# A change to a kernel

A Trainium2 kernel in raw Bass. Each change is traced through the code before it is run; then its result is given, and at the end why.

## The inputs

From the reference program:

~~~python
D_MODEL = 2048
BATCH = 1
SEQ = 128
DEPTH = 1
DEC_BATCH = 1
DEC_SEQ = 256
PAST_LEN = 128
GRID_W = 64
N_HEADS = 16
N_KV_HEADS = 4
HEAD_DIM = D_MODEL // N_HEADS
Q_WIDTH = N_HEADS * HEAD_DIM
KV_WIDTH = N_KV_HEADS * HEAD_DIM
HY_WIDTH = D_MODEL // 2
HY_SHORT_K = 3
HY_EMB_DIM = 33
HY_FILTER_HIDDEN = 64
HY_FAST_DECAY = 0.3
HY_SLOW_DECAY = 1.5
HY_DECAY_TARGET = 1e-2
N_BRANCH = 2
IN_WIDTH = Q_WIDTH + 2 * KV_WIDTH + 3 * HY_WIDTH + N_BRANCH * D_MODEL
N_EXPERTS = 16
EXPERT_FF = D_MODEL // 2
CAPACITY_FACTOR = 2
Q_BLOCK = 128
ROPE_THETA = 10000.0
NORM_EPS = 1e-6
kernel_name = 'hybrid_diffusion_attn_hyena_ec_step'
~~~

The reference program's inputs, by name, type and shape:

~~~text
x_prompt: float32 [1, 128, 2048]
x_sample: float32 [1, 256, 2048]
cache_k_ctx: float32 [1, 1, 128, 4, 128]
cache_v_ctx: float32 [1, 1, 128, 4, 128]
c: float32 [1, 2048]
c_ctx: float32 [2048]
w_ada: float32 [1, 2048, 12288]
b_ada: float32 [1, 12288]
g_pre_mix: float32 [1, 2048]
g_post_mix: float32 [1, 2048]
g_pre_ffn: float32 [1, 2048]
g_post_ffn: float32 [1, 2048]
w_in: float32 [1, 2048, 10240]
q_norm_g: float32 [1, 128]
k_norm_g: float32 [1, 128]
w_attn_o: float32 [1, 2048, 2048]
hy_conv_w: float32 [1, 3, 3072]
hy_conv_b: float32 [1, 3072]
hy_f1_w: float32 [1, 33, 64]
hy_f1_b: float32 [1, 64]
hy_sin_freq: float32 [1, 64]
hy_f2_w: float32 [1, 64, 64]
hy_f2_b: float32 [1, 64]
hy_f3_w: float32 [1, 64, 2048]
hy_skip: float32 [1, 1024]
w_hy_o: float32 [1, 1024, 2048]
w_out: float32 [1, 2048, 2048]
w_router: float32 [1, 2048, 16]
w_exp_gate: float32 [1, 16, 2048, 1024]
w_exp_up: float32 [1, 16, 2048, 1024]
w_exp_down: float32 [1, 16, 1024, 2048]
~~~

## The kernel

This version passes the check below. Parts that the changes do not touch are left out, as marked.

~~~python
from contextlib import ExitStack
import math
import numpy as np
import concourse.bass as bass
from concourse import mybir
F32 = mybir.dt.float32
ALU = mybir.AluOpType
ACT = mybir.ActivationFunctionType
AX_X = mybir.AxisListType.X
ds = bass.ds
P = 128
D = 2048
KT = D // P
NC_ = 512
HK = 8
TC, TL = 128, 256
T = TC + TL
TH = T // 2
MT = T // P
# ... lines 20 to 28 left out
NE = 16
FF = D // 2
# ... lines 31 to 43 left out
PIECES, RELEASES = 24, 21
# ... lines 45 to 53 left out
def build(nc, x_prompt, x_sample, cache_k, cache_v, cols, w_ada, w_in, qk_g, w_attn_o, f1_w, f_vec, f2_w,
# ... lines 55 to 57 left out
    with ctx:
# ... lines 59 to 62 left out
        def view(t, off, *dims):
            n = int(np.prod(dims))
            v = t[:, off:off + n]
            if len(dims) == 1:
                return v
            names = "abcd"[:len(dims)]
            return v.rearrange(f"p ({' '.join(names)}) -> p {' '.join(names)}",
                               **{k: d for k, d in zip(names[1:], dims[1:])})
        ring_t = sb("ring", 4 * HK * NC_)
        RA, RB, RC = sb("RA", MT * D), sb("RB", MT * D), sb("RC", MT * D)
        RE, RF, RG = sb("RE", 2 * MT * D), sb("RF", 3072), sb("RG", 2048)
# ... lines 74 to 76 left out
        XX = sb("XX", 3840)
        ring = view(ring_t, 0, 4, HK, NC_)
# ... lines 79 to 86 stand in the diff
        sel16 = KC[:, N_COLS + T_SEL16:N_COLS + T_SEL16 + 16]
        slot_no = KC[:, N_COLS + T_SLOT:N_COLS + T_SLOT + 32]
# ... lines 89 to 92 left out
        kT = view(RA, 0, NKV, T + PAST)
        prob, probT = view(RA, 2048, 2 * 384 + TC), view(RA, 2944, 896)
# ... lines 95 to 102 stand in the diff
        fwd_l, fwd_c = view(RC, 3072, 2, 2, TL), view(RC, 4096, 2, TC)
# ... lines 104 to 110 stand in the diff
        f1 = view(RE, 10240, P)
        f2 = view(RE, 10368, P)
        zf = view(RE, 11264, T)
        fv = view(RE, 11776, 3)
        hyT = view(RE, 0, 3 * HYT, T)
        first_a, first_b = view(RC, 0, 6, NC_), view(RF, 0, 2, NC_)
        first_c = view(RE, 9216, 4, NC_)
        uN = view(RE, 9216, MT, HYW)
        kN, vN = view(RE, 3072, MT, KVW), view(RE, 4608, MT, KVW)
        q_at = ((RF, 0), (RE, 6144), (RE, 7680), (RE, 9216))
# ... lines 121 to 129 stand in the diff
        ones2 = view(RE, 2 * D, P)
        f_g = view(RE, 2 * D + P, MT, D)
        sq_scr = view(RF, 0, D)
        t_a, t_b = view(RF, 1536, NC_), view(RF, 2048, NC_)
        gain_b = view(RF, 2560, 2, HD)
        sig_a, y_a = [view(RA, 5760, T), view(RE, 11776, T)], [view(XX, 3072, T), view(XX, 3456, T)]
        h_s1, h_s2, h_s4 = view(XX, 0, HK, TH), view(XX, 1536, HK, TH), view(RA, 4224, HK, TH)
        f_s3, f_s4 = view(RC, 0, HK, TH), view(RC, 1536, HK, TH)
        f_w1, f_w2 = view(RF, 0, HK, P), view(RF, 1024, HK, P)
        y_f = [view(XX, 3072, 2, T), view(RE, 11264, 2, T)]
# ... lines 140 to 189 left out
        B_T, B_TR1 = (0, 1, 6, 7), (4, 5, 7)
        B_DOWN = ((2, 3), (0, 1), (2, 3), (0, 1))
        A0, A1 = (3, 5), (4, 0)
        MODS_AT = 384
        def bank(b, n=512, off=0, p0=0, p1=P):
            return PS[p0:p1, b, off:off + n]
        landed = [sem(f"landed{j}") for j in range(4)]
        blocks_used = sem("blocks_used")
        out_copied, out_added = sem("out_copied"), sem("out_added")
        hy_tile, qkv_tile, wo_tile = (sem(n) for n in ("hy_tile", "qkv_tile", "wo_tile"))
        unit, unit_read, unit_added, unit_weights, mixed = (
            sem(n) for n in ("unit", "unit_read", "unit_added", "unit_weights", "mixed"))
        piece_in = [sem(f"piece_in{j}") for j in range(12)]
        piece_used, gu_done, down_done = sem("piece_used"), sem("gu_done"), sem("down_done")
# ... lines 204 to 227 left out
        wo_mul, diag_ready, g_bc, g_used = (
            sem(n) for n in ("wo_mul", "diag_ready", "g_bc", "g_used"))
# ... lines 230 to 232 left out
        lg_mm, lg_cp, lg_nat, lg_sub, lg_exp, aff_ready, aff_tr, v_ready, v_tr, sel_ready, sel2_ready = (
            sem(n) for n in ("lg_mm", "lg_cp", "lg_nat", "lg_sub", "lg_exp", "aff_ready", "aff_tr",
# ... lines 235 to 250 left out
        N_GA = N_GH + 20
        N_WO = N_GA + 24
        N_EX = N_WO + 8
# ... lines 254 to 263 left out
        def arrived(n):
            return 16 * (n // 4) + (0, 16, -16, -16)[n % 4] - (32 if n % 4 >= 2 and n >= N_GH else 0)
# ... lines 266 to 283 left out
        def unit_at(which, p, j):
            return HEAD_UNITS.index((which, p, j)) + 1
        def sum_at(which, p, c):
            return HEAD_SUMS.index((which, p, c)) + 1
        def by_unit(n):
            return N_GH <= n < N_GA and not from_ada(n) or N_WO <= n < N_WO + 6
        def last_unit(n):
            if n >= N_WO:
                return unit_at("out", (n - N_WO) // 2, 6 if n % 2 else 4)
            c, r = (n - N_GH) // 5, (n - N_GH) % 5
            return unit_at("proj", 2 * c + 1, 6) if r == 3 else unit_at("gate", 2 * c + r // 2, 6)
        def by_pe(n):
            return 4 * B_HY + 2 + sum(not from_ada(i) and not by_unit(i) for i in range(N_QKV, n + 1))
        def by_dve(n):
            return 8 + sum(from_ada(i) and not no_load(i) for i in range(N_QKV, n + 1))
# ... lines 299 to 310 stand in the diff
                return len(mine) + q // 8 + 1
            g = e * PIECES + q
            other = [h for h in mine if home_of(*divmod(h, PIECES)) != home_of(e, q) and g < h < g + 3]
            return sum(h <= max([g] + other) for h in mine)
        def behind(e, q):
            g = e * PIECES + q
            for d in range(g - 1, -1, -1):
                if home_of(*divmod(d, PIECES)) == home_of(e, q):
                    return divmod(d, PIECES)
# ... lines 320 to 325 left out
        def _(sp):
            def turn(b, parts):
                for j, (w, h, c) in enumerate(parts):
                    if b is not None:
                        sp.wait_ge(blocks_used, b * 4 + (j - 3))
                    sp.dma_start(ring[:, j], block(w, h, c)).then_inc(landed[j], 16)
# ... lines 332 to 343 left out
            for t, c in enumerate((0, 4)):
                for j in range(4):
                    if t:
                        sp.wait_ge(blocks_used, j + 1)
                    sp.dma_start(quarters[:, j], w_ada[j * NC_:(j + 1) * NC_, c * NC_:(c + 2) * NC_]
                                 .rearrange("(k p) n -> p k n", p=P)).then_inc(landed[j], 16)
# ... lines 350 to 356 left out
            sp.wait_ge(blocks_used, 4 * B_HY - 2)
            sp.dma_start(ring[:, 1, 0:4, :], rows_of_first(12, 16)).then_inc(landed[1], 16)
            def hyena_pair(s):
                if s == 2:
                    sp.wait_ge(blocks_used, 4 * B_HY - 3)
                elif s == 3:
                    sp.wait_ge(blocks_used, 4 * B_HY + 2)
                else:
                    sp.wait_ge(unit, unit_at("hyena", s - 2, 6))
                sp.dma_start(wide[:, s % 2], columns_of(w_in, 6 + s // 2, s % 2)).then_inc(landed[s % 2], 16)
            def hyena_ada(b, h):
                if b == 8:
                    sp.wait_ge(blocks_used, 4 * B_HY - 1 + h)
                else:
                    sp.wait_ge(ada_used, 2 * (b - 9) + h + 1)
                sp.dma_start(ring[:, 2 + h], block(w_ada, h, b)).then_inc(landed[2 + h], 16)
# ... lines 373 to 390 left out
            def slot_free(n):
                if N_QKV <= n < N_QKV + 2:
                    sp.wait_ge(unit, unit_at("hyena", 10 + n - N_QKV, 6))
                elif n < N_QKV + 4:
                    sp.wait_ge(ada_used, 7 + n - (N_QKV + 2))
                elif from_ada(n - 4):
                    sp.wait_ge(ada_used, by_dve(n - 4))
                elif n - 4 == N_WO + 6:
                    sp.wait_ge(blocks_used, by_pe(N_WO - 1) + 1)
                elif n - 4 == N_WO + 7:
                    sp.wait_ge(wo_tile, 4)
                elif by_unit(n - 4):
                    sp.wait_ge(unit, last_unit(n - 4))
                else:
                    sp.wait_ge(blocks_used, by_pe(n - 4))
            def half_block(n, w, h, c):
                slot_free(n)
                sp.dma_start(ring[:, n % 4], block(w, h, c)).then_inc(landed[n % 4], 16)
            def two_tiles(n, w, c, s):
                slot_free(n)
                sp.dma_start(wide[:, n % 4], columns_of(w, c, s)).then_inc(landed[n % 4], 16)
# ... lines 412 to 435 left out
            for c in range(4):
                two_tiles(N_GH + 5 * c, w_in, 16 + c, 0)
                half_block(N_GH + 5 * c + 1, w_ada, 0, 16 + c)
                half_block(N_GH + 5 * c + 3, w_hy_o, 0, c)
                two_tiles(N_GH + 5 * c + 2, w_in, 16 + c, 1)
                half_block(N_GH + 5 * c + 4, w_ada, 1, 16 + c)
            for p in range(8):
# ... lines 443 to 451 stand in the diff
                return w_down[ds(e * FF + k * P, P), :]
            def down_quarter(e, c, r):
                rows = e * FF + r * NC_
                return w_down[rows:rows + NC_, c * NC_:(c + 1) * NC_].rearrange("(k p) n -> p k n", p=P)
            def piece_free(e, q):
                if q < 14:
                    sp.wait_ge(piece_used, e * RELEASES + 2 * (q // 2 + 1))
                elif q < 16:
                    sp.wait_ge(gu_done, 2 * e + 2)
                elif q < 23:
                    sp.wait_ge(piece_used, e * RELEASES + 14 + (q - 15))
                else:
# ... lines 464 to 488 stand in the diff
                    if q < 7:
                        sp.wait_ge(piece_used, e * RELEASES + (q - 6))
                    elif q == 7:
                        sp.wait_ge(down_done, e * 2)
                    elif q < 22:
                        sp.wait_ge(piece_used, e * RELEASES + (q - q % 2 - 6))
                    else:
                        sp.wait_ge(gu_done, e * 2 + 2)
                    load_piece(e, q, q % 8)
            def last_two():
                e = NE - 2
                base = e * RELEASES
                for q in range(2 * PIECES):
                    if q < 7:
                        sp.wait_ge(piece_used, base + (q - 6))
                    elif q == 7:
                        sp.wait_ge(down_done, 2 * e)
                    elif q < 22:
                        sp.wait_ge(piece_used, base + (q - q % 2 - 6))
                    elif q < 24:
                        sp.wait_ge(gu_done, 2 * e + 2)
                    elif q < 38:
                        sp.wait_ge(piece_used, base + 14 + (q - q % 2 - 22))
                    elif q < 40:
                        sp.wait_ge(gu_done, 2 * e + 4)
                    elif q % 2 == 0:
                        sp.wait_ge(piece_used, base + 28 + ((q - 40) // 2 + 1))
                    else:
                        sp.wait_ge(down_done, 2 * e + ((q - 40) // 2 + 1))
                    slot = pieces[:, q % 8, :]
                    if q < 32:
                        sp.dma_start(slot, gate_piece(w_up if q % 2 else w_gate, e + q // 16, q % 16 // 2))\
                            .then_inc(piece_in[q % 8], 16)
# ... lines 522 to 527 stand in the diff
            with sp.Fori(3, NE - 2) as e:
                expert(e)
            last_two()
# ... lines 531 to 536 left out
        def _(pe):
            mm, trp = nc.tensor.matmul, nc.tensor.transpose
            def ada(b, j):
                pe.wait_ge(landed[j], b * 16 + 16)
# ... lines 541 to 544 left out
                last.then_inc(blocks_used, 1)
            def ada_quarter(t, j):
                pe.wait_ge(landed[j], t * 16 + 16)
# ... lines 548 to 551 left out
                last.then_inc(blocks_used, 1)
# ... lines 553 to 559 left out
            def ada_sums(b, acc=acc_c, to=None):
                pe.wait_ge(acc_ready, b - 7)
                for j in range(4):
                    last = mm(bank(7, 2, to + 2 * j) if to else PS[:, 6, ds(b * 8 + 2 * j, 2)], acc[0][:, paired(j)], halves, start=True, stop=True)
                last.then_inc(cols_done, 1)
            def block_in(n):
                pe.wait_ge(landed[n % 4], arrived(n))
# ... lines 567 to 578 left out
            def tokens(n, b0, lhs, free, free_at, done, then):
                for h in range(2):
                    block_in(n + h)
                    for m in range(MT):
# ... lines 583 to 588 left out
                        if m == MT - 1:
                            last.then_inc(blocks_used, 1)
# ... lines 591 to 874 left out
            def bank_read(which, p, j):
                if j >= 2:
                    pe.wait_ge(unit_read, unit_at(which, p, j - 2))
                elif p > 0:
                    pe.wait_ge(unit_read, unit_at(which, p - 1, 6 - j))
            def weights_of(p):
                return early_w if p < 3 else late_w
            def gate_units(p, j0, j1):
                n, w = gate_at(p), weights_of(p)
                for j in range(j0, j1):
# ... lines 885 to 906 left out
                    last.then_inc(unit, 1)
            def proj_units(p, j0, j1):
# ... lines 909 to 911 left out
                for j in range(j0, j1):
# ... lines 913 to 931 left out
                    last.then_inc(unit, 1)
            pe.wait_ge(qkv_raw, 18)
            for t in range(KT):
# ... lines 935 to 942 stand in the diff
                    ada_sums(15)
# ... lines 944 to 949 stand in the diff
                if t < KT - 1:
                    queries(t + 1)
# ... lines 952 to 960 left out
            pe.wait_ge(unit_read, unit_at("gate", KT // 2 - 1, 6))
            def gate_pair(p):
# ... lines 963 to 966 left out
                product(b0, quarter(n, 0, 0), lambda k: hT[:, k, 0:TH], True).then_inc(g_unit, 1)
                if p > 0:
                    pe.wait_ge(g_added, 3 * p)
                product(b1, quarter(n, 1, 0), lambda k: hT[:, HK + k, 0:TH], True).then_inc(g_unit, 1)
# ... lines 971 to 978 left out
                product(b0, quarter(n, 0, 1), lambda k: hT[:, k, TH:T], False).then_inc(g_unit, 1)
# ... lines 980 to 983 left out
                product(b0, lambda k: g_w4[:, k, :], lambda k: hT[:, HK + k, TH:T], False).then_inc(blocks_used, 1)
            def head(k):
                return qN[k // 4][:, k % 4, :, :].rearrange("p m d -> p (m d)")
            def proj_pair(p):
# ... lines 988 to 1010 left out
                product(b0, lambda k: p_w4[:, k, :], lambda k: head(HK + k)[:, TH:T], False).then_inc(blocks_used, 1)
# ... lines 1012 to 1021 left out
            def tile_columns(i):
                m = TILES[i]
                for c in range(4):
# ... lines 1025 to 1029 left out
                    for j in range(4):
                        last = trp(bank(B_T[c], P, j * P), res[:, m, paired(4 * c + j)], ident)
                    last.then_inc(tr2, 1)
            def tile_logits(i):
                m = TILES[i]
                pe.wait_ge(tr2_a, min(4 * i + 4, 10))
                if i == 2:
                    pe.wait_ge(tr2_v, 2)
# ... lines 1038 to 1044 stand in the diff
                block_in(n)
                if q == 0:
                    pe.wait_ge(mixed, KT + HK * (h + 1))
                elif h == 0 and q >= 2:
                    pe.wait_ge(wo_mul, 4 * (q - 2) + 1)
# ... lines 1050 to 1054 left out
                elif q == 3:
                    last.then_inc(blocks_used, 1)
            def out_units(q, j0, j1):
                n, b0, b1 = N_WO + 2 * q, 0 if q == 3 else 4, 1 if q == 3 else 5
                wa, wb = ring[:, n % 4], ring[:, (n + 1) % 4]
                lo, hi = slice(0, 2 * P), slice(2 * P, NC_)
                def part(b, x, w, start):
                    for k in range(HK):
                        last = mm(bank(b, 2 * P), x(k), w(k), start=start and k == 0, stop=k == HK - 1,
                                  skip_group_check=not start)
                    return last
                for j in range(j0, j1):
                    if j == 0:
                        if 0 < q < 3:
                            pe.wait_ge(wo_mul, 4 * q)
                        elif q == 3:
                            block_in(n)
                        last = part(b0, lambda k: mixT[:, k, P:2 * P], lambda k: wa[:, k, lo], True)
                    elif j == 1:
                        if 0 < q < 3:
                            pe.wait_ge(out_added, 3 * q)
                        elif q == 3:
                            block_in(n + 1)
                        last = part(b1, lambda k: mixT[:, HK + k, P:2 * P], lambda k: wb[:, k, lo], True)
                    elif j == 2:
                        pe.wait_ge(forms, 5)
                        pe.wait_ge(unit_weights, IN_OUT + 3 * q + 1)
                        pe.wait_ge(out_copied, 3 * q + 1)
                        last = part(b0, lambda k: w_s2[:, k, :], lambda k: w_t2[:, k, :], False)
                    elif j == 3:
                        pe.wait_ge(out_added, 3 * q + 1)
                        last = part(b1, lambda k: w_s1[:, k, :], lambda k: w_t1[:, k, :], True)
                    elif j == 4:
                        pe.wait_ge(unit_weights, IN_OUT + 3 * q + 2)
                        pe.wait_ge(out_copied, 3 * q + 2)
                        last = part(b0, lambda k: mixT[:, k, 2 * P:T],
                                    (lambda k: w_t3[:, k, :]) if q == 3 else (lambda k: wa[:, k, hi]), False)
                    elif j == 5:
                        pe.wait_ge(out_copied, 3 * q + 3)
                        last = part(b1, lambda k: w_s4[:, k, :], lambda k: wb[:, k, hi], False)
                    else:
                        pe.wait_ge(unit_weights, IN_OUT + 3 * q + 3)
                        pe.wait_ge(out_added, 3 * q + 2)
                        last = part(b0, lambda k: mixT[:, HK + k, 2 * P:T],
                                    (lambda k: w_t2[:, k, :]) if q == 3 else (lambda k: wb[:, k, lo]), False)
                    last.then_inc(unit, 1)
            for q in range(3):
                context_half(q, 0)
# ... lines 1103 to 1115 stand in the diff
            out_units(3, 0, 7)
            context_half(3, 0)
# ... lines 1118 to 1169 left out
            def scatter(pair, i, m, t):
                if m == 0:
                    pe.wait_ge(e_yc, pair * 4 + (i + 3))
                for u in range(2):
                    n = 2 * t + u
                    pe.wait_ge(e_acc, pair * 12 + (n + 1))
                    mm(bank(4 + n % 3), s_cur[0:64 + SLOTS, m * P:(m + 1) * P],
                       ye[0:64 + SLOTS, 2 * i + u, :], start=True, stop=True).then_inc(e_sc, 1)
            def expert(e, pair=None, turn=None, at=3, rest=None, gates=False):
                first = at == 0
                def beside(t):
                    if pair is not None:
                        scatter(pair, t // MT, t % MT, t)
# ... lines 1183 to 1189 stand in the diff
                    pe.wait_ge(sc_st, pair + 1)
                if gates:
                    pe.wait_ge(e_yc, 2 * e)
                for i in range(KT // 2):
# ... lines 1194 to 1210 left out
                    if i < KT // 2 - 1:
                        last.then_inc(piece_used, 2)
# ... lines 1213 to 1236 left out
                for k in range(HK):
# ... lines 1238 to 1245 left out
                    if k < HK - 1:
                        last.then_inc(piece_used, 1)
# ... lines 1248 to 1257 left out
            expert(NE - 4, pair=NE // 2 - 3)
            expert(NE - 3, turn=NE // 2 - 2, gates=True)
            def last_two():
                e, pair = NE - 2, NE // 2 - 1
                def landing(q):
                    pe.wait_ge(piece_in[q % 8], (e - 3) * 48 + 16 * (loads_of(3, 0) + q // 8))
                def gate_up(d, beside):
                    pe.wait_ge(xe_st, e + d)
                    for i in range(KT // 2):
                        q = 16 * d + 2 * i
                        landing(q)
                        landing(q + 1)
                        for k in range(2):
                            kk = 2 * i + k
                            for n in range(2):
                                for u in range(2):
                                    last = mm(bank(n, p0=64 * u, p1=64 * u + SLOTS), x_cur[:, kk, :],
                                              pieces[:, (q + u) % 8, k * FF + n * NC_:k * FF + (n + 1) * NC_],
# ... lines 1276 to 1278 left out
                        if i < KT // 2 - 1:
                            last.then_inc(piece_used, 2)
# ... lines 1281 to 1299 left out
                def down_part(c, d, r):
# ... lines 1301 to 1310 left out
                    elif c < 2:
                        last.then_inc(piece_used, 1)
# ... lines 1313 to 1339 left out
        def _(act):
# ... lines 1341 to 1400 left out
            def read_units(which, p, j0, j1):
# ... lines 1402 to 1407 left out
                to = (dst[0][:, 0:TH], x[0], dst[1][:, 0:TH], dst[1][:, TH:T], x[1], x[2], dst[0][:, TH:T])
# ... lines 1409 to 1526 left out
            def gate_quarters(p):
# ... lines 1528 to 1539 left out
                act.wait_ge(blocks_used, by_pe(n))
                A(sig_a[0][:, TH:T], bank(b0, TH), ACT.Tanh, scale=0.5).then_inc(g_copied, 1)
            def proj_quarters(p):
# ... lines 1543 to 1549 left out
                act.wait_ge(blocks_used, by_pe(n))
# ... lines 1551 to 1564 left out
                A(sq_scr, res[:, m, :], ACT.Square, accum_out=ss_r[:, m:m + 1]).then_inc(sumsq_r, 1)
                act.drain()
            def columns_copy(i, parts):
# ... lines 1568 to 1574 stand in the diff
                act.drain()
            def context_squares(q):
                act.wait_ge(wo_tile, q + 1)
                sum_squares(bank(2 + q % 2), q)
            def read_out(q):
                b0, b1, c = 0 if q == 3 else 4, 1 if q == 3 else 5, q * NC_
                for j, (b, m, at) in ((0, (b0, 1, c)), (2, (b0, 1, c + 2 * P)), (3, (b1, 2, c + 2 * P))):
                    act.wait_ge(unit, unit_at("out", q, j))
                    A(mix[:, m, at:at + 2 * P], bank(b, 2 * P), ACT.Copy).then_inc(out_copied, 1)
            def latent_squares(q):
# ... lines 1585 to 1588 left out
                act.wait_ge(unit, unit_at("out", q, 6))
# ... lines 1590 to 1606 left out
            act.wait_ge(lg_sub, 1)
# ... lines 1608 to 1686 left out
        def _(pool):
# ... lines 1688 to 1707 left out
            def add_units(which, p, c):
# ... lines 1709 to 1714 left out
                if c == 11:
                    pool.wait_ge(unit_read, unit_at(which, p, 1))
                    d, x = dst[0][:, 0:TH], x[0]
                elif c == 22:
                    pool.wait_ge(unit_read, unit_at(which, p, 4))
                    d, x = dst[1][:, TH:T], x[1]
                else:
                    pool.wait_ge(unit_read, unit_at(which, p, 5))
# ... lines 1723 to 1752 left out
            def pair_selection(p):
                pool.wait_ge(sg_tr, p)
                g_.tensor_copy(sel_cur, selG[:, :, ds(p, 1), :].rearrange("x m o s -> x m (o s)")).then_inc(sg_cur, 1)
            def next_inputs(e):
                pool.wait_ge(gu_done, e * 2 + 2)
# ... lines 1758 to 1764 stand in the diff
            pool.wait_ge(sg_ready, MT)
            g_.tensor_copy(sel_cur, selG[:, :, 0, :]).then_inc(sg_cur, 1)
            next_inputs(1)
            g_.memset(facc[:, :, :], 0.0).then_inc(facc_zero, 1)
# ... lines 1769 to 1791 left out
        def _(dve):
            V = nc.vector
# ... lines 1794 to 1826 left out
            for k in range(0, KT, 2):
                dve.wait_ge(tr1, k + 1)
                V.tensor_copy(hT[:, k, :], bank(B_TR1[k % 3], T)).then_inc(tr1_v, 1)
# ... lines 1830 to 1856 left out
            for m in range(MT):
# ... lines 1858 to 1860 left out
                tt(hN[:, m, 0:HYW], hN[:, m, 0:HYW], hN[:, m, HYW:D], ALU.subtract).then_inc(f_sumdiff, 1)
# ... lines 1862 to 2044 left out
            def qk_ready():
                dve.drain()
                V.memset(SM[:, 121:122], 0.0).then_inc(qk_done, 1)
# ... lines 2048 to 2114 left out
            def merge(p):
                dve.wait_ge(sig_ready, p + 1)
                dve.wait_ge(unit_read, unit_at("proj", p, 6))
# ... lines 2118 to 2121 left out
            def read_block(b):
                dve.wait_ge(cols_done, b + 1)
                tt(mod[:, 4 * b:4 * b + 4, :], bank(7, 8, MODS_AT).rearrange("p (a c) -> p a c", c=2),
                   col[:, C_BADA + 4 * b:C_BADA + 4 * b + 4].unsqueeze(2).to_broadcast([P, 4, 2]), ALU.add)
                dve.drain()
            def ada_beside_heads(k0, k1):
                for k in range(k0, k1):
# ... lines 2129 to 2132 left out
                            dve.wait_ge(cols_done, 16 + c)
                        in_ring(n)
# ... lines 2135 to 2141 stand in the diff
            def pair_weights(p):
                n, w = gate_at(p), early_w if p < 3 else late_w
                in_ring(n)
                if p > 0:
                    dve.wait_ge(unit, unit_at("proj", p - 1, 3))
# ... lines 2147 to 2159 left out
            def fourth_gate(p):
                w, b = early_w if p < 3 else late_w, wide[:, gate_at(p) % 4]
                dve.wait_ge(unit, unit_at("gate", p, 1))
# ... lines 2163 to 2167 left out
            def proj_weights(p):
# ... lines 2169 to 2171 left out
                dve.wait_ge(unit, unit_at("gate", p, 3))
# ... lines 2173 to 2179 left out
            def fourth_proj(p):
                w, c, b = early_w if p < 3 else late_w, p % 2 * 2 * P, ring[:, hyo_at(p) % 4]
                dve.wait_ge(unit, unit_at("proj", p, 1))
# ... lines 2183 to 2202 left out
            def three_weights(n, w1, w2):
                dve.wait_ge(landed[n % 4], arrived(n))
# ... lines 2205 to 2213 left out
            def add_11(d, unit, p, b1, copied, added):
                dve.wait_ge(unit, 6 * p + 2)
                dve.wait_ge(copied, 4 * p + 1)
                tt(d[0][:, 0:TH], d[0][:, 0:TH], bank(b1, TH), ALU.add).then_inc(added, 1)
            def add_22(d, unit, p, b0, copied, added):
                dve.wait_ge(unit, 6 * p + 5)
                dve.wait_ge(copied, 4 * p + 3)
                tt(d[1][:, TH:T], d[1][:, TH:T], bank(b0, TH), ALU.add).then_inc(added, 1)
            def add_12(d, unit, p, b1, copied, added):
                dve.wait_ge(unit, 6 * p + 6)
# ... lines 2224 to 2235 left out
            def ada_steps(p, k0, k1):
                n = N_GA + 3 * p + 2
                if k0 == 0:
                    dve.wait_ge(cols_done, 20 + p // 2)
                    dve.wait_ge(landed[n % 4], arrived(n))
# ... lines 2241 to 2244 left out
            for t in range(KT):
                p = t // 2
# ... lines 2247 to 2254 stand in the diff
                if t == 0:
                    dve.wait_ge(qkv_raw, 18)
                    tt(hT[:, 0:HK, TH:T], hT[:, 0:HK, 0:TH], hT[:, 0:HK, TH:T], ALU.subtract).then_inc(forms, 1)
# ... lines 2258 to 2260 left out
                    V.memset(SM[:, 121:122], 0.0).then_inc(mod2_read, 1)
# ... lines 2262 to 2275 left out
                        ada_beside_heads(STEP_AT[t], STEP_AT[t] + 2)
                dve.wait_ge(at_trp, t + 1)
# ... lines 2278 to 2283 stand in the diff
                    fourth_proj(p)
            three_weights(N_GA, g_w1, g_w2)
# ... lines 2286 to 2291 left out
            for p in range(KT // 2):
# ... lines 2293 to 2297 left out
                else:
                    dve.wait_ge(blocks_used, by_pe(n - 2))
# ... lines 2300 to 2309 left out
                if p < KT // 2 - 1:
                    dve.wait_ge(blocks_used, by_pe(n))
# ... lines 2312 to 2332 left out
            def out_weights(q):
# ... lines 2334 to 2336 left out
                if q > 0:
                    dve.wait_ge(unit, unit_at("out", q - 1, 3))
# ... lines 2339 to 2347 left out
            def fourth_out(q):
                wa, wb = of_ring(q)
                dve.wait_ge(unit, unit_at("out", q, 2 if q == 3 else 1))
# ... lines 2351 to 2353 left out
            def add_out(q, part):
                b0, b1, c = 0 if q == 3 else 4, 1 if q == 3 else 5, q * NC_
                lo, hi = slice(c, c + 2 * P), slice(c + 2 * P, c + NC_)
                if part == 11:
                    dve.wait_ge(unit, unit_at("out", q, 1))
                    dve.wait_ge(out_copied, 3 * q + 1)
                    d, b = mix[:, 1, lo], b1
                elif part == 22:
                    dve.wait_ge(unit, unit_at("out", q, 4))
                    dve.wait_ge(out_copied, 3 * q + 3)
                    d, b = mix[:, 2, hi], b0
                else:
                    dve.wait_ge(unit, unit_at("out", q, 5))
                    dve.wait_ge(out_copied, 3 * q + 2)
                    d, b = mix[:, 1, hi], b1
                tt(d, d, bank(b, 2 * P), ALU.add).then_inc(out_added, 1)
# ... lines 2370 to 2375 left out
            V.memset(SM[:, 121:122], 0.0).then_inc(mod3_read, 1)
# ... lines 2377 to 2395 left out
            def gated_out(q, m):
# ... lines 2397 to 2399 left out
                if m == 0:
                    dve.wait_ge(sumsq3, 4 * q + 1 if q < 3 else 16)
                    tt(mix[:, 0, qs], bank(2 + q % 2), g_rows[:, 0, qs], ALU.mult).then_inc(wo_mul, 1)
                elif m == 1:
                    dve.wait_ge(sumsq3, done + 2)
                    tt(mix[:, 1, qs], mix[:, 1, qs], g_rows[:, 1, qs], ALU.mult).then_inc(wo_mul, 1)
                else:
                    dve.wait_ge(sumsq3, done + 3)
                    tt(mix[:, 2, hi], mix[:, 2, hi], g_rows[:, 1, hi], ALU.mult).then_inc(wo_mul, 1)
                    dve.wait_ge(sumsq3, done + 4)
                    tt(mix[:, 2, lo], bank(0 if q == 3 else 4, 2 * P), g_rows[:, 1, lo], ALU.mult).then_inc(wo_mul, 1)
            for q in range(2):
# ... lines 2412 to 2420 stand in the diff
                add_out(q, 12)
                gated_out(q, 1)
# ... lines 2423 to 2425 left out
            for c in range(2):
                tt(wr_amp[:, c, :, :], wr[:, :, :], amp[:, 1, :, c].unsqueeze(2).to_broadcast([P, KT, 32]), ALU.mult)
                tt(wr_shift[:, c, :, :], wr[:, :, 0:NE],
# ... lines 2429 to 2433 left out
            def residual(i):
# ... lines 2435 to 2438 left out
                ts_(smx[:, m:m + 1], smx[:, m:m + 1], 0.25 / D, EPS, ALU.mult, ALU.add).then_inc(means, 1)
# ... lines 2440 to 2445 left out
            V.tensor_copy(b_row[:, :, :], bank(6, 2 * NE).rearrange("p (c e) -> p c e", c=2)).then_inc(b_copied, 1)
# ... lines 2447 to 2458 left out
            add_out(3, 22)
            dve.wait_ge(xres_in, 32)
            add_out(3, 12)
# ... lines 2462 to 2464 left out
            residual(1)
            gated_out(3, 0)
# ... lines 2467 to 2473 stand in the diff
            V.memset(aff[:, MT, :], -1.0)
            dve.wait_ge(roots, MEAN_ROUTER + 1)
            dve.wait_ge(lg_nat, 1)
            for m in range(MT):
                stt(out=aff[:, AT[m], :], in0=PS[:, 3, m * NE:(m + 1) * NE], scalar=rstd_r[:, m:m + 1],
                    in1=b_row[:, min(m, 1), :], op0=ALU.mult, op1=ALU.add)
# ... lines 2480 to 2485 left out
            tt(real, real, over_experts(smx), ALU.subtract).then_inc(lg_sub, 1)
# ... lines 2487 to 2545 left out
            def accumulate(pair, i, m, t):
                for u in range(2):
# ... lines 2548 to 2550 left out
                    tt(facc[:, m, q], facc[:, m, q], bank(4 + n % 3), ALU.add).then_inc(e_acc, 1)
# ... lines 2552 to 2713 left out
~~~

## The check

Each version is built for the chip and then run in the instruction-level simulator with its race detector on. The run must end, and the outputs must be finite and agree with the reference within bounds. A version can fail by a data race, a semaphore race, a deadlock, NaN or inf, wrong values, a read of memory that it has not written, or a refusal by the build. The simulator fills memory that was never written with NaN and refuses most reads of bytes that still belong to an earlier tile.

## Change 1, to the kernel above

~~~diff
--- before.py
+++ after.py
@@ -79,8 +79,9 @@
         wide = view(ring_t, 0, 4, KT, 2 * P)
         quarters = view(ring_t, 0, 4, 4, 2 * NC_)
         pieces = view(ring_t, 0, 8, 2 * FF)
-        homes = [pieces[:, j, :] for j in range(8)] + [view(RC, j * 2 * FF, 2 * FF) for j in range(3)] + \
-            [view(RE, j, 2 * FF) for j in (8192, 10240, 6144)] + [view(RB, j * 2 * FF, 2 * FF) for j in range(3)]
+        homes = [pieces[:, j, :] for j in range(8)] + [view(RB, j * 2 * FF, 2 * FF) for j in (0, 2, 1)] + \
+            [view(RE, j, 2 * FF) for j in (10240, 8192, 6144)] + [view(RC, j * 2 * FF, 2 * FF) for j in range(3)] + \
+            [view(XX, 0, 2 * FF)]
         col = KC[:, 0:N_COLS]
         ident = KC[:, N_COLS + T_ID:N_COLS + T_ID + P]
         sel2 = KC[:, N_COLS + T_SEL2:N_COLS + T_SEL2 + 2]
@@ -95,8 +96,7 @@
         qT = view(RA, 3840, T)
         res = view(RA, 0, MT, D)
         hT = view(RB, 0, KT, T)
-        selG, sel_cur = view(RB, 0, MT, NE // 2, P), view(RB, 3072, MT, P)
-        ye = view(RB, 4096, 4, NC_)
+        facc = view(RB, 0, MT, D)
         xn = view(RC, 0, MT, D)
         Z = view(RC, 0, 3, 2, NC_)
         dft_t = view(RC, 3072, 2560)
@@ -104,7 +104,9 @@
         inv_l, inv_c = view(RC, 4352, 2, 2, TL), view(RC, 5376, 2, TC)
         rope_t = view(RC, 5632, 2, 2, HD)
         mixT = view(RC, 0, KT, T)
-        facc = view(RC, 0, MT, D)
+        rT = view(RC, 0, KT, T)
+        selG, sel_cur = view(RC, 0, MT, NE // 2, P), view(RC, 3072, MT, P)
+        ye = view(RC, 4096, 4, NC_)
         hN = view(RE, 0, MT, D)
         dec = view(RE, 6144, MT, HYW)
         f3 = view(RE, 9216, HYW)
@@ -121,9 +123,9 @@
         qN = [view(t, off, 4, MT, HD) for t, off in q_at]
         kcN, vcN = view(RE, 10752, KVW), view(RE, 11264, KVW)
         mix = view(RE, 0, MT, D)
-        wr_amp = view(RE, 6144, 2, KT, 32)
-        wr_shift = view(RE, 7168, 2, KT, NE)
-        wr_sum, b_row = view(RE, 7680, 2 * NE), view(RE, 7712, 2, NE)
+        wr_amp = view(RG, 1024, 2, KT, 32)
+        wr_shift = view(XX, 3072, 2, KT, NE)
+        wr_sum, b_row = view(XX, 3584, 2 * NE), view(XX, 3616, 2, NE)
         g_rows = view(RE, 8192, 2, D)
         xeT = view(RE, 0, NE, KT, SLOTS)
         g2_rows = view(RE, 0, 2, D)
@@ -299,12 +301,22 @@
         def qkv_at(i):
             return N_QKV + 4 * i
         QKV_ORDER = (4, 5, 0, 1, 2, 3)
-        RING, SUMS, ROWS, SELS, OUTS = [0, 1, 2, 3, 4, 5, 6, 7], [8, 9, 10], [11, 12, 13], [14, 15], [16]
-        HOMES = RING + SUMS + ROWS + SELS + OUTS + RING + SUMS + ROWS + SELS + RING + ROWS + RING + ROWS + RING + ROWS[:1] + RING
+        RING_A, RING_B, RING = [0, 1, 2, 3], [4, 5, 6, 7], [0, 1, 2, 3, 4, 5, 6, 7]
+        SUMS, LATENT, CONTEXT, AHEAD, SELS, OUTS, FORMS = [8, 9, 10], [11], [12], [13], [14, 15], [16], [17]
+        HOMES = AHEAD + RING_A + SUMS[:1] + FORMS + SUMS[1:] + LATENT + RING_B + CONTEXT + SELS + OUTS + \
+            AHEAD + RING_A + SUMS + LATENT + RING_B + CONTEXT + SELS + \
+            FORMS + AHEAD + RING_A + LATENT + RING_B + CONTEXT + \
+            FORMS + AHEAD + RING_A + LATENT + CONTEXT + FORMS + AHEAD + RING + RING
         def home_of(e, q):
             return HOMES[e * PIECES + q] if e < 3 else q % 8
         def sem_of(home):
-            return home if home < 8 else min(8 + (home - 8) // 2, 11)
+            return home if home < 8 else (8, 9, 10, 13, 12, 11, 14, 15, 15, 14)[home - 8]
+        def piece_sem(home):
+            n = sem_of(home)
+            return piece_in[n] if n < 12 else landed[n - 12]
+        def before_pieces(home):
+            n = sem_of(home)
+            return 0 if n < 12 else arrived(N_EX + n - 16)
         def loads_of(e, q):
             mine = [g for g in range(3 * PIECES) if sem_of(home_of(*divmod(g, PIECES))) == sem_of(home_of(e, q))]
             if e >= 3:
@@ -443,9 +455,6 @@
                 two_tiles(N_GA + 3 * p, w_in, 12 + p // 2, p % 2)
                 two_tiles(N_GA + 3 * p + 1, w_attn_o, p // 2, p % 2)
                 half_block(N_GA + 3 * p + 2, w_ada, p % 2, 20 + p // 2)
-            for c in range(4):
-                for h in range(2):
-                    half_block(N_WO + 2 * c + h, w_out, h, c)
             def gate_piece(w, e, i):
                 return w[ds(e * D + i * 2 * P, 2 * P), :].rearrange("(p k) n -> p (k n)", k=2)
             def down_piece(e, k):
@@ -464,25 +473,36 @@
                     sp.wait_ge(down_done, 2 * e + 2)
             def load_piece(e, q, home):
                 if q < 16:
-                    sp.dma_start(homes[home], gate_piece(w_up if q % 2 else w_gate, e, q // 2)).then_inc(piece_in[sem_of(home)], 16)
+                    sp.dma_start(homes[home], gate_piece(w_up if q % 2 else w_gate, e, q // 2)).then_inc(piece_sem(home), 16)
                 else:
-                    sp.dma_start(homes[home], down_piece(e, q - 16)).then_inc(piece_in[sem_of(home)], 16)
+                    sp.dma_start(homes[home], down_piece(e, q - 16)).then_inc(piece_sem(home), 16)
             def first_expert():
-                for q in range(PIECES):
-                    if q < 8:
-                        slot_free(N_EX + q // 2)
-                    elif q == 11:
+                for q in range(1, PIECES):
+                    home = home_of(0, q)
+                    if q >= 18:
+                        piece_free(*behind(0, q))
+                    elif home < 8:
+                        slot_free(N_EX + home // 2)
+                    elif home in (8, 17):
+                        sp.wait_ge(unit, unit_at("out", 3, 3))
+                    elif home == 9:
+                        sp.wait_ge(unit, unit_at("out", 3, 4))
+                    elif home == 10:
+                        sp.wait_ge(unit, unit_at("out", 3, 6))
+                    elif home == 11:
+                        sp.wait_ge(wo_mul, 15)
+                    elif home == 12:
                         sp.wait_ge(wo_mul, 16)
-                    elif q == 13:
-                        sp.wait_ge(lg_sub, 1)
-                    elif q == 14:
+                    else:
                         sp.wait_ge(lg_mm, MT)
-                    elif q >= 17:
-                        piece_free(*behind(0, q))
-                    load_piece(0, q, home_of(0, q))
+                        if home == 14:
+                            sp.wait_ge(piece_sem(17), before_pieces(17) + 16)
+                    load_piece(0, q, home)
             def early_expert(e):
                 for q in range(PIECES):
                     piece_free(*behind(e, q))
+                    if e == 1 and home_of(e, q) == 15:
+                        sp.wait_ge(piece_sem(16), before_pieces(16) + 32)
                     load_piece(e, q, home_of(e, q))
             def expert(e):
                 for q in range(PIECES):
@@ -522,6 +542,12 @@
                     else:
                         sp.dma_start(slot.rearrange("p (k n) -> p k n", k=4),
                                      down_quarter(e + q % 4 // 2, (q - 32) // 4, q % 2)).then_inc(piece_in[q % 8], 16)
+            for c in range(4):
+                for h in range(2):
+                    half_block(N_WO + 2 * c + h, w_out, h, c)
+                if c == 1:
+                    sp.wait_ge(blocks_used, by_pe(N_WO - 2))
+                    load_piece(0, 0, home_of(0, 0))
             first_expert()
             early_expert(1)
             early_expert(2)
@@ -935,8 +961,6 @@
                 p = t // 2
                 if t > 0:
                     attend(t - 1)
-                    if t % 4 == 0:
-                        ada_sums(15 + t // 4, to=MODS_AT)
                 scores(t)
                 if t == 0:
                     gate_units(0, 0, 2)
@@ -944,6 +968,8 @@
                     gate_units(0, 2, 4)
                 elif t % 2 == 0:
                     gate_units(p, 0, 4)
+                    if t % 4 == 0:
+                        ada_sums(15 + t // 4, to=MODS_AT)
                 else:
                     gate_units(p, 4 if p else 5, 7)
                 probabilities(t)
@@ -1038,7 +1064,7 @@
                 for k in range(KT):
                     g = k % 4
                     last = mm(bank(2, P, m * P, p0=32 * g, p1=32 * g + 32), wr_amp[:, min(m, 1), k, :],
-                              hT[:, k, m * P:(m + 1) * P], start=k < 4, stop=k >= KT - 4)
+                              rT[:, k, m * P:(m + 1) * P], start=k < 4, stop=k >= KT - 4)
                 last.then_inc(lg_mm, 1)
             def context_half(q, h):
                 n = N_WO + 2 * q + h
@@ -1103,13 +1129,15 @@
                 if q == 0:
                     ada_sums(23)
                 context_half(q, 1)
+                if q == 0:
+                    out_units(0, 0, 2)
                 if q < 2:
                     broadcast_gates(4 * q, 6, ones, diag_ready, g_bc, g_used)
                 else:
                     pe.wait_ge(wr_split, 2)
                     pe.wait_ge(g_used, 8)
                     mm(bank(6, 2 * NE), ones, wr_sum, start=True, stop=True).then_inc(b_mm, 1)
-                out_units(q, 0, 4)
+                out_units(q, 0 if q else 2, 4)
                 if q < 2:
                     broadcast_gates(4 * q + 2, 6, ones, diag_ready, g_bc, g_used)
                 out_units(q, 4, 7)
@@ -1183,7 +1211,8 @@
                     if gates and t < 4:
                         broadcast_gates(2 * t, 2, ones2, diag2_ready, g2_bc, g2_used)
                 def landing(q):
-                    pe.wait_ge(piece_in[sem_of(home_of(at, q))], (e - at) * 48 + 16 * loads_of(at, q))
+                    home = home_of(at, q)
+                    pe.wait_ge(piece_sem(home), (e - at) * 48 + (16 * loads_of(at, q) + before_pieces(home)))
                 if not first:
                     pe.wait_ge(xe_st, e)
                 if pair is not None:
@@ -1568,7 +1597,7 @@
                 m = TILES[i]
                 for c in range(parts):
                     act.wait_ge(tr2, 4 * i + c + 1)
-                    A(hT[:, 4 * c:4 * c + 4, m * P:(m + 1) * P], bank(B_T[c]).rearrange("p (k t) -> p k t", k=4),
+                    A(rT[:, 4 * c:4 * c + 4, m * P:(m + 1) * P], bank(B_T[c]).rearrange("p (k t) -> p k t", k=4),
                       ACT.Copy).then_inc(tr2_a, 1)
             def sum_squares(src, at):
                 A(sq_scr[:, 0:src.shape[1]], src, ACT.Square, accum_out=ss_out[:, at:at + 1]).then_inc(sumsq3, 1)
@@ -1758,7 +1787,7 @@
                 g_.tensor_copy(x_cur[:, :, :], xeT[:, ds(e + 1, 1), :, :].rearrange("p o k s -> p (o k) s"))\
                     .then_inc(xe_st, 1)
             next_inputs(0)
-            pool.wait_ge(piece_used, 15)
+            pool.wait_ge(piece_used, 16)
             g_.memset(ye[:, :, :], 0.0).then_inc(zeros, 1)
             pool.wait_ge(piece_used, RELEASES + 10)
             g_.memset(selG[:, :, :, :], 0.0).then_inc(zeros, 1)
@@ -2135,7 +2164,7 @@
                     ada_half(h, lambda i: ring[:, n % 4, i, :], acc_c, kk, kk + 1)
                     if k % 16 == 15:
                         ada_fold(acc_c)
-            STEPS = (2, 4, 4, 6) + (4,) * 12
+            STEPS = (2,) + (4,) * 14 + (6,)
             STEP_AT = [sum(STEPS[:t]) for t in range(KT + 1)]
             def in_ring(n):
                 dve.wait_ge(landed[n % 4], arrived(n))
@@ -2247,8 +2276,6 @@
                 if t % 2 == 0 and t > 0:
                     pair_weights(p)
                 maxima(t)
-                if t > 0 and t % 4 == 0:
-                    read_block(15 + t // 4)
                 normalise(t)
                 if t % 2 == 0:
                     third_gate(p)
@@ -2278,6 +2305,8 @@
                 V.tensor_copy(probT[:, 512:896], bank(B_P[1], 384)).then_inc(at_pb, 1)
                 if t % 2 == 0:
                     proj_weights(p)
+                    if t > 0 and t % 4 == 0:
+                        read_block(15 + t // 4)
                     ada_beside_heads(STEP_AT[t] + (2 if t else 0), STEP_AT[t + 1])
                 else:
                     ada_beside_heads(STEP_AT[t] + (2 if t > 1 else 0), STEP_AT[t + 1])
@@ -2412,9 +2441,12 @@
                 if q > 0:
                     out_weights(q)
                 third_out(q)
+                if q == 0:
+                    add_out(q, 11)
                 gate_rows(0, g_rows, 6, diag_ready, g_bc, g_used, 4 * q, 4 * q + 2)
                 gated_out(q, 0)
-                add_out(q, 11)
+                if q > 0:
+                    add_out(q, 11)
                 fourth_out(q)
                 gate_rows(0, g_rows, 6, diag_ready, g_bc, g_used, 4 * q + 2, 4 * q + 4)
                 add_out(q, 22)
@@ -2467,7 +2499,7 @@
             residual(2)
             for c in range(2, 4):
                 dve.wait_ge(tr2, 8 + c + 1)
-                V.tensor_copy(hT[:, 4 * c:4 * c + 4, 0:P], bank(B_T[c]).rearrange("p (k t) -> p k t", k=4))\
+                V.tensor_copy(rT[:, 4 * c:4 * c + 4, 0:P], bank(B_T[c]).rearrange("p (k t) -> p k t", k=4))\
                     .then_inc(tr2_v, 1)
             dve.wait_ge(sumsq_r, MT)
             ts_(ss_r, ss_r, 1.0 / D, EPS, ALU.mult, ALU.add).then_inc(means, 1)
~~~

### Trace

1. The diff, hunk by hunk.
- `homes`: 8-10 move to RB (offsets 0, 4096, 2048), 11-13 to RE (10240, 8192, 6144), 14-16 to RC (0, 2048, 4096), new home 17 is XX 0:2048.
- `facc` moves to RB. `rT`, `selG`, `sel_cur`, `ye` lie in RC.
- `wr_amp` moves to RG 1024:2048, `wr_shift` to XX 3072:3584, `wr_sum` and `b_row` to XX 3584:3648.
- New `HOMES`, `sem_of`, `piece_sem`, `before_pieces`; semaphore numbers 12-15 are `landed[0..3]`.
- SP: `first_expert` gets new waits, the `w_out` loads move down, piece (0,0) is issued after `c == 1`.
- PE: `ada_sums` moves behind `gate_units`, logits read `rT`, `out_units(0, 0, 2)` comes earlier, `landing` uses `piece_sem`.
- ACT and DVE: the copies write `rT`.
- Pool: `piece_used` 15 becomes 16.
- DVE: `STEPS` reshaped, `read_block` later, `add_out(0, 11)` earlier.

2. Bounds and length. RG ends at 2048 of 2048, XX at 3648 of 3840, `rT` is 16·384 = 6144 of RC. No allocation changes. `HOMES` has 18+16+12+8+2+8+8 = 72 = 3·24 entries. Expert 0: 13,0,1,2,3,8,17,9,10,11,4,5,6,7,12,14,15,16,13,0,1,2,3,8. Expert 1: 9,10,11,4,5,6,7,12,14,15,17,13,0,1,2,3,11,4,5,6,7,12,17,13. Expert 2: 0,1,2,3,11,12,17,13, then the ring twice. Sizes hold.

3. Offsets on `landed`. N_EX = N_WO + 8 = N_GH + 52. `before_pieces` for number 12+j is `arrived(N_EX - 4 + j)`, the last `w_out` half in slot j, provided N_EX % 4 = 0; N_GH is left out. Home 11 uses `landed[1]`, home 12 `landed[0]`, 14 and 17 `landed[2]`, 15 and 16 `landed[3]`. Can a piece increment meet an older `block_in` wait? Home 17 is issued behind `unit_at("out", 3, 3)`, after PE passed `block_in(n)` and `block_in(n + 1)` at j = 0, 1 for n = N_WO+6. Homes 11 and 12 follow `wo_mul` 15 and 16, long after blocks N_WO+4, +5. Piece (0,0) uses `piece_in[11]`. No older PE wait is exposed.

4. Shared semaphores. The Trainium skill, DMA: Bandwidth & Descriptors, warns that with two DMAs in flight on one semaphore the later one's increments can fill the earlier one's count. `landed[2]` loads: g = 6 (17), 15 (14), 32 (14), 34 (17), 46, 54. g = 15 is issued after `sp.wait_ge(piece_sem(17), before_pieces(17) + 16)`, so PE's wait for +16 sees only g = 6. For g = 32, `other` contains 34, so PE waits for four loads, +64. `landed[3]`: g = 16 (15), 17 (16), 33 (15). For g = 16 `other` contains 17, giving +32; g = 33 is issued after `before_pieces(16) + 32`. These two new lines close the pairs. g = 32 and g = 34 follow `piece_free` of g = 15 and g = 6, hence PE's earlier waits.

5. Later experts. Each ring slot appears in HOMES: slot 0 at g = 1, 19, 36, 48, 56, 64 (six loads), slot 4 at g = 10, 27, 41, 60, 68 (five). `last_two` waits `16 * (loads_of(3, 0) + q // 8)` for every slot, using slot 0's count. With e = 14: base 11·48 = 528, and `loads_of(3, 0)` = 6+1 = 7. Slot 0 before `last_two` holds 6 + 11·3 = 39 loads = 624; q = 0 waits 528 + 112 = 640, exact. Slot 4 holds 5 + 33 = 38 loads = 608; load q = 4 brings 624, while the wait is 640.

6. Does this disagree with the passing code? Old HOMES: RING at g = 0-7, 17-24, 33-40, 44-51, 55-62, 64-71, six loads for all eight slots, so one count served all. In the new list RING_A appears four times before `RING + RING` (g = 1, 19, 36, 48) and RING_B three times (g = 10, 27, 41): the fourth group `FORMS + AHEAD + RING_A + LATENT + CONTEXT` has no RING_B. Recount of the total: homes 0-3 six each (24), 4-7 five each (20), 8, 9, 10 two each (6), 11 four, 12 four, 13 five, 14 two, 15 two, 16 one, 17 four: 24+20+6+4+4+5+2+2+1+4 = 72. The imbalance is real. `expert` with `at=3` is unaffected, since `loads_of(at, q)` counts per slot: slot 4, e = 3, q = 4 waits 16·6, exact.

7. Following step 5. In `gate_up(0)`, i = 2 calls `landing(4)`: `piece_in[4] >= 640`. The value 640 needs the next load into slot 4, q = 12. SP issues it after `sp.wait_ge(piece_used, base + (q - q % 2 - 6))` = base + 6, with base = 14·21 = 294. PE adds 2 per i: after i = 0 and 1 `piece_used` is base + 4, given 21 releases per expert. The step to base + 6 is the increment on the last matmul of i = 2, which stands behind the blocked wait. SP passes q = 8, 9 (base + 2) and q = 10, 11 (base + 4), then stops at q = 12. No other DMA increments `piece_in[4]`: `sem_of` gives 4 only for home 4. PE waits for SP and SP for PE, on every schedule.

8. Could something fail earlier? `rT` over `mixT`: ACT's copy waits `tr2`, raised by PE transposes; `context_half(3, ·)` reads `mixT` after `out_units(3, 0, 7)`. Whether `tile_columns(0)` follows it is in lines left out. The tile copied last on DVE is columns 0:P, which suggests the context tile goes last.

9. RB homes over `hT`: loaded behind out units of q = 3, after the gate products that read `hT` on PE. What else lives in RB then (`w_t3`, `w_t2`, `w_t1` in lines 140-189) is left out; the waits at j = 3, 4, 6 match last readers `w_t1`/`w_s1`, `w_t3`, `w_t2`. Homes 11, 12 over `g_rows` rows 1 and 0: `wo_mul` 15 is the last of m = 1, 2 for q = 3, and 16 is `gated_out(3, 0)`. Both closed. RC homes wait `lg_mm` = 3, the last read of `rT`.

10. Pool. `ye` is home 16, g = 17, down k = 1, released at 14 + 2 = 16. `selG` covers homes 14 and half of 15, g = 32, 33 (q = 8, 9), released at 21 + 10 = 31. `facc` follows `next_inputs(1)`, `gu_done` ≥ 4, after g = 24, 25 and g = 23. All match.

11. Reordered heads. `STEPS` sums to 2+56+6 = 64; STEP_AT[4] = 14, so step 15 folds in t = 4 before `at_trp` is awaited, if lines 2262-2275 place it as printed; PE's `ada_sums(16)` needs only that, and step 16 waits `cols_done` after it. `add_out(0, 11)` needs units 0, 1, now issued before `broadcast_gates`. No cycle shows.

12. Weighing. The places with lines left out (steps 8, 9, 11) carry a possible earlier race but show none in print. The wait of step 7 is unsatisfiable on every schedule. The run is expected to hang at `landing(4)` of `last_two`.

Verdict before the run: it deadlocks (chance of passing: 3 in 100).

### Result

The version deadlocked.

~~~text
DeadlockException: Deadlock detected!
simulate(): machine quiescent with 22 timeline(s) still parked — deadlock:
  core 0 I-12029: parked on SemWait { wait: SyncWait { sync_type: semaphore, id: 248, ant_name: Some("e_sc"), wait_mode: sem_ge_imm, wait_value: Some(75), wait_reg: None }, receive_overhead_ns: 7 }
  core 0 I-631: parked on SemWait { wait: SyncWait { sync_type: semaphore, id: 127, ant_name: Some("piece_used"), wait_mode: sem_ge_imm, wait_value: Some(300), wait_reg: None }, receive_overhead_ns: 0 }
  core 0 I-6915: parked on SemWait { wait: SyncWait { sync_type: semaphore, id: 119, ant_name: Some("piece_in4"), wait_mode: sem_ge_imm, wait_value: Some(640), wait_reg: None }, receive_overhead_ns: 12 }
[cut]
~~~

## Trying a fix

Steps 5 and 7 found this. The message's `piece_in4` wait for 640 is PE's `landing(4)`; its `piece_used` wait for 300 is SP's before q = 12. The repair must count each slot's own loads; the `e_sc` wait likely follows. The message is cut.

~~~diff
--- before.py
+++ after.py
@@ -1290,5 +1290,5 @@
                 e, pair = NE - 2, NE // 2 - 1
                 def landing(q):
-                    pe.wait_ge(piece_in[q % 8], (e - 3) * 48 + 16 * (loads_of(3, 0) + q // 8))
+                    pe.wait_ge(piece_in[q % 8], (e - 3) * 48 + 16 * loads_of(3, q))
                 def gate_up(d, beside):
                     pe.wait_ge(xe_st, e + d)
~~~

`loads_of(3, q)` takes the home q % 8 and adds q // 8 + 1, so slots 0-3 keep their waits and slots 4-7 wait one load less: 624 for q = 4, exactly its load. The later rounds follow in steps of 16. Nothing is moved, so no new race is expected. The remaining risk is a fault in the tail that the hang hid, or wrong values from an earlier place, seen only at the final comparison. Chance of passing: 90 in 100.

The patched version passed the check.

The run confirms that `loads_of(3, q)` ends the hang and that no second fault shows in the simulator; the patched version was not run on a chip. The patch cures the fault: each slot's wait now matches its own loads, and waits for slots 0-3 keep their values. It gives up no overlap and no part of the change, and no other printed line uses one slot's count for all. The try's link from `e_sc` to the stalled PE rested on left-out lines.

## Why change 1 failed

The rule comes from the code: a landing wait must cover the awaited load, and the loads that bring the semaphore to its value must be ones that SP can issue before PE passes the wait. Each ring slot has its own semaphore, and here the exact value is 16 times that slot's loads up to and including the awaited one. A higher value is not wrong in itself: on the shared `landed[3]` the wait for g = 16 also counts g = 17, which SP issues without needing that wait to pass. In `last_two` the one load too many was q = 12, which SP issues only after PE has passed `landing(4)`. Before the change `HOMES` held `RING` six times, so slot 0's count was right for all eight slots. A chip would hang too (not run); the Trainium skill, Debugging Trainium Hangs, lists unsatisfiable semaphore waits as a cause.

The trace in hindsight. Steps 5 to 7 decided it, by the real cause, and they hold. Step 3 rested on N_EX % 4 = 0 with N_GH left out. It also did not list the repeated `block_in` of `context_half(3, 0)`. That wait is safe, because home 17's increment is ordered after the increments that the wait counted: PE had already passed the same wait in `out_units(3, 0, 7)`. Step 8 guessed the tile order; steps 9 and 11 rested partly on left-out lines. The patched version keeps all those lines and passes, which settles these doubts for the simulator's check only. The trace named no second fault.

To carry over. When a table that assigns loads to buffer slots is rearranged, count each slot's entries again and recompute every unchanged wait that uses one slot's count for all slots.
